# A change to a kernel

A Trainium2 kernel in raw Bass. Each change is traced through the code before it is run; then its result is given, and at the end why.

## The inputs

From the reference program:

~~~python
D_MODEL = 1024
BATCH = 1
SEQ = 512
DEPTH = 1
D_MIX = 2 * D_MODEL
D_CONV = D_MIX // 2
D_LRU = D_MIX - D_CONV
CONV_GROUPS = 8
LRU_HEADS = 8
LRU_HEAD_DIM = D_LRU // LRU_HEADS
CONV_KERNEL = 31
SHORT_CONV = 4
LRU_C = 8.0
D_IN = 3 * D_CONV + 2 * D_LRU
EPS = 1e-6
N_META = 16
GRID_W = 64
Q_BLOCK = 128
ROPE_THETA = 10000.0
MLA_HEADS = 4
Q_LORA = 256
KV_LORA = 128
NOPE_DIM = 128
ROPE_DIM = 64
V_DIM = 128
QK_DIM = NOPE_DIM + ROPE_DIM
GQA_HEADS = 4
GQA_KV_HEADS = 2
GQA_DIM = 128
AXIAL_HALF = GQA_DIM // 2
MLA_WIDTH = MLA_HEADS * V_DIM
GQA_WIDTH = GQA_HEADS * GQA_DIM
MIX_WIDTH = MLA_WIDTH + GQA_WIDTH
IN_SPLITS = (Q_LORA, KV_LORA, ROPE_DIM, GQA_HEADS * GQA_DIM, GQA_KV_HEADS * GQA_DIM, GQA_KV_HEADS * GQA_DIM)
IN_COLS = sum(IN_SPLITS)
IN_OFFSETS = tuple(int(o) for o in np.cumsum(IN_SPLITS)[:-1])
N_EXPERTS = 32
TOP_K = 4
D_FF = D_MODEL
SWIGLU_LIMIT = 7.0
SWIGLU_ALPHA = 1.702
RMS_EPS = 1e-6
LN_EPS = 1e-5
DEEPNORM_ALPHA = (2.0 * DEPTH) ** 0.25
def setup_inputs(seed=0):
    out = dict(first_inputs(seed))
    for name, value in second_inputs(seed + 1).items():
        if name != "x":
            out[name + "_2"] = value
    return out
def setup_inputs(seed=0):
    import zlib
    import numpy as np
    out = dict(_drawn_inputs(seed))
    spreads = {}
    factors = {'dw_b': 4.444,
     'cln_b': 6.888,
     'pw2_b': 3.803,
     'br': 8.0,
     'bi': 4.67,
     'g_q_a_2': 4.67,
     'g_q_gqa_2': 5.606,
     'g_k_gqa_2': 5.089,
     'b_router_2': 3.538,
     'b_gate_up_2': 8.0,
     'b_down_2': 6.41,
     'ln2_b_2': 2.853}
    for name, (base, spread) in spreads.items():
        noise = np.random.default_rng([zlib.crc32(name.encode()), seed]).standard_normal(out[name].shape)
        drawn = base * np.exp(spread * noise) if base else spread * noise
        out[name] = __import__('jax').numpy.asarray(drawn.astype(out[name].dtype))
    for name, factor in factors.items():
        out[name] = (out[name] * factor).astype(out[name].dtype)
    return out
~~~

## The kernel

This version passes the check below. Parts that the changes do not touch are left out, as marked.

~~~python
from contextlib import ExitStack
import math
import concourse.bass as bass
from concourse import mybir
F32 = mybir.dt.float32
F32R = mybir.dt.float32r
I32 = mybir.dt.int32
U32 = mybir.dt.uint32
ALU = mybir.AluOpType
ACT = mybir.ActivationFunctionType
AX = mybir.AxisListType
P = 128
D = 1024
KD = D // P
T = 512
TC = T // P
# ... lines 17 to 24 left out
E = 32
TOPK = 4
# ... lines 27 to 30 left out
NONE = 4096.0
ITEMS = 64
BLOCKS = E * 4
# ... lines 34 to 43 left out
for _name, _n in (("ident", P), ("ones", P), ("mean", P), ("before", P), ("iota", P), ("over_e", 96), ("over_t", 96),
                  ("dst", 16), ("part1", 1), ("tok", TC), ("eps6", 1), ("eps5", 1), ("hln2", 1), ("tiny", 1), ("one", 1)):
# ... lines 46 to 79 left out
class Steps:
    def __init__(self, eng, sem):
        self.eng, self.sem, self.n = eng, sem, 0
    def go(self, ins):
        self.n += 1
        ins.then_inc(self.sem, 1)
    def wait(self):
        self.eng.wait_ge(self.sem, self.n)
    def link(self, ins):
        self.go(ins)
        self.wait()
def program(nc, a, out, h1_dram, y_dram):
    slot_rows = nc.dram_tensor("slot_rows", (P * BLOCKS, 2), F32, kind="Internal").ap()
    slot_blocks = slot_rows.rearrange("(p b) w -> p b w", b=BLOCKS)
    with ExitStack() as ctx:
        sems = {}
        def sig(name):
            if name not in sems:
                sems[name] = ctx.enter_context(nc.semaphore(name))
            return sems[name]
        def sb(name, shape, dt=F32):
            return ctx.enter_context(nc.sbuf_tensor(name, shape, dt))
        ps = ctx.enter_context(nc.psum_tensor("ps", [P, 8, 512], F32))
# ... lines 103 to 117 left out
        with nc.sbuf_tensor("arena_head", [P, R_FROM], F32):
            with nc.sbuf_tensor("arena_r", [P, R_TO - R_FROM], F32R) as arena_r:
                pass
        FILL_AT = ARENA - 842
# ... lines 122 to 129 left out
        def cst(name, lo=0, hi=None, p=P):
            o, n = CONST[name]
            return const[0:p, o + lo:o + (n if hi is None else hi)]
# ... lines 133 to 161 left out
        fill = arena[:, FILL_AT:FILL_AT + 2 * BLOCKS].rearrange("p (b w) -> p b w", w=2)
        fill_i = arena[:, FILL_AT:FILL_AT + 2 * BLOCKS].bitcast(I32).rearrange("p (b w) -> p b w", w=2)
# ... lines 164 to 235 left out
        h1 = h
# ... lines 237 to 251 left out
        gT = m3.take(T, of=arena_r)
# ... lines 253 to 267 left out
        gates = m3.take(TC, TOPK)
        dcur = m3.take(TC, 2)
        cum3 = m3.take(E)
        oh1 = gsig[:, 0, :].rearrange("p (t n) -> p t n", t=TC)
# ... lines 272 to 297 left out
        spare, ln_shift = col("spare", 1), col("ln_shift", TC)
# ... lines 299 to 302 left out
        idx_first = sb("idx_first", [P, 2], I32)
        slot_first = sb("slot_first", [P, 2])
        idx_g, idx_s, gate_s = slots[:, 0:1].bitcast(I32), slots[:, 2:3].bitcast(I32), slots[:, 3:4]
        pair_rows = slots[:, 4:36].rearrange("p (j w) -> p j w", w=2)
        pair_rows_i = slots[:, 4:36].bitcast(I32).rearrange("p (j w) -> p j w", w=2)
        row_at = sb("row_at", [P, TC * TOPK], I32)
        bint = sb("bint", [1, ITEMS], I32)
        eint = sb("eint", [1, ITEMS], I32)
        nint = sb("nint", [1, 1], I32)
# ... lines 312 to 314 left out
        ONE = cst("one")
        IDENT = cst("ident")
# ... lines 317 to 360 left out
        def both_rows(tt, e):
            ident = cst("ident")
            return tt(eo[:], ident[:, bass.ds(e, 1)].to_broadcast([P, P]), ident[:, bass.ds(e + E, 1)].to_broadcast([P, P]),
# ... lines 364 to 422 left out
        def _(sp):
# ... lines 424 to 489 left out
            with sp.Fori(1, n_items) as i:
                e = sp.value_load(eint[0:1, bass.ds(i, 1)], min_val=0, max_val=E - 1)
                for j in range(EXPERT_TILES):
                    before = (i - 1) if j < SLOTS else i
                    wait_alone(sp, sig("lo_ready"), sp.to_reg(before * PAIRS + (LEAD + (j - SLOTS) % EXPERT_TILES + 1)))
# ... lines 495 to 497 left out
            for t in range(TC):
                sp.dma_start(ybuf[t], y_dram[t * P:(t + 1) * P, :]).then_inc(sig(f"side{t}_in"), 16)
# ... lines 500 to 507 left out
        def _(pool):
# ... lines 509 to 528 left out
            for k in range(KD):
                G.tensor_scalar(crep[:, k, :], cst("ones"), c_act[:, k:k + 1], None, ALU.mult).then_inc(sig("crep"), 1)
# ... lines 531 to 533 left out
            pool.wait_ge(sig("slots_made"), 2)
# ... lines 535 to 554 left out
            pool.dma_start(tab[:, 0:TC, :], a["tab"][0:T, :].rearrange("(t p) n -> p t n", p=P)).then_inc(sig("tab_in"), 16)
            pool.dma_start(tab[0:META, TC, :], a["tab"][T:L, :]).then_inc(sig("tab_in"), 16)
            load_rows(qk_rows[:], "g_qk", 2 * P + E, sig("rows2_in"))
            pool.wait_ge(sig("o_taken"), 8 * TC)
            pool.dma_start(wrouter, a["w_router_2"].rearrange("(k p) e -> p k e", p=P)).then_inc(sig("router_in"), 16)
            load_rows(ln_rows[:, 0, :], "ln1_g", D, sig("ln_rows_in"))
            load_rows(ln_rows[:, 1, :], "ln1_b", D, sig("ln_rows_in"))
            for q in range(2):
                pool.dma_start(bgu_raw[q * E:(q + 1) * E, :], a["b_gate_up_2"][:, :]).then_inc(sig("bgu_in"), 16)
            nc.gpsimd.memset(bgu_raw[2 * E:, :], 0.0).then_inc(sig("pads_zero"), 1)
            pool.wait_ge(sig("pads_zero"), 3)
            for q in range(3):
                pool.dma_start(bdown_raw[q * E:(q + 1) * E, :], a["b_down_2"][:, :]).then_inc(sig("bias_in"), 16)
            nc.gpsimd.memset(bdown_raw[3 * E:, :], 0.0).then_inc(sig("pads_zero"), 1)
            pool.wait_ge(sig("pads_zero"), 4)
            nc.gpsimd.memset(xe, 0.0).then_inc(sig("pads_zero"), 1)
            pool.wait_ge(sig("pads_zero"), 5)
            pool.wait_ge(sig("o_used"), 5)
            nc.gpsimd.memset(gm4[:, :, 3 * E:], 0.0).then_inc(sig("pads_zero"), 1)
            for t in range(TC):
                pool.wait_ge(sig("h1_ready"), t + 1)
# ... lines 576 to 588 stand in the diff
                                             bounds_check=last_token, oob_is_err=False).then_inc(sig("gathered"), 16)
            def store_pairs(lo, hi):
                for j in range(lo, hi):
                    nc.gpsimd.indirect_dma_start(out=slot_rows, out_offset=bass.IndirectOffsetOnAxis(row_at[:, j:j + 1], 0), in_=pair_rows[:, j, :],
                                                 in_offset=None, bounds_check=last_slot, oob_is_err=True).then_inc(sig("slots_stored"), 16)
            pool.wait_ge(sig("idx0_ready"), 1)
            gather(idx_first[:, 0:1])
            pool.wait_ge(sig("oh_ready"), 1)
            by_k = lambda x: x.rearrange("p (t k) e -> p t k e", t=TC)
            pst.link(G.tensor_tensor(by_k(mkt), by_k(mk), posm.rearrange("p t (o e) -> p t o e", o=1).to_broadcast([P, TC, TOPK, E]), ALU.mult))
            for n in (16, 8, 4, 2):
                pst.link(G.tensor_tensor(mkt[:, :, 0:n], mkt[:, :, 0:n], mkt[:, :, n:2 * n], ALU.add))
            pst.link(G.tensor_tensor(place, mkt[:, :, 0], mkt[:, :, 1], ALU.add))
            pst.link(G.tensor_scalar(over, place, float(P), None, ALU.is_ge))
            for x in (2 * P, 3 * P):
                pst.link(G.tensor_scalar(over_x, place, float(x), None, ALU.is_ge))
                pst.link(G.tensor_tensor(over, over, over_x, ALU.add))
            pst.link(G.tensor_scalar(place, place, float(BLOCKS), None, ALU.mult))
            pst.link(G.tensor_scalar(over, over, float(1 - P * BLOCKS), None, ALU.mult))
            pst.link(G.tensor_tensor(place, place, over, ALU.add))
            pst.link(G.tensor_scalar(over, if4, 4.0, None, ALU.mult))
            pst.link(G.tensor_tensor(place, place, over, ALU.add))
            pst.link(G.tensor_copy(row_at[:], place))
            pool.wait_ge(sig("slots_made"), 3)
            store_pairs(0, 2)
            pool.wait_ge(sig("idx0_ready"), 4)
            pool.wait_ge(sig("xt_ps"), 2)
            gather(idx_first[:, 1:2])
            store_pairs(2, 8)
            pool.wait_ge(sig("y_ready"), 1)
            pool.wait_ge(sig("idx0_ready"), 3)
            pool.dma_start(slot_s, slot_first[:]).then_inc(sig("slot_s_in"), 16)
            pool.wait_ge(sig("hi_used"), SPLITS + 11)
            both_rows(nc.gpsimd.tensor_tensor, 1)
            store_pairs(8, TC * TOPK)
            pool.wait_ge(sig("list_ready"), 3)
# ... lines 625 to 633 stand in the diff
                    b = pool.value_load(bint[0:1, bass.ds(item, 1)], min_val=0, max_val=BLOCKS - 1)
                    pool.dma_start(dst.rearrange("p (o w) -> p o w", o=1), slot_blocks[:, bass.ds(b, 1), :]).then_inc(signal, 16)
                wait_alone(pool, sig("xt_ps"), pool.to_reg(m * 2 + 2))
                wait_alone(pool, sig("slot_g_in"), pool.to_reg(m * 16))
                gather(idx_g)
                wait_alone(pool, sig("y_ready"), pool.to_reg(m + 1))
                scatter()
                wait_alone(pool, sig("gathered"), pool.to_reg(m * 16 + 32))
                load_slots(slot_g, m + 2, sig("slot_g_in"))
                wait_alone(pool, sig("scattered"), pool.to_reg(m * 16))
                load_slots(slot_s, m, sig("slot_s_in"))
                wait_alone(pool, sig("hi_used"), pool.to_reg(m * CHUNKS + (SPLITS + 11)))
                e = pool.value_load(eint[0:1, bass.ds(m + 1, 1)], min_val=0, max_val=E - 1)
                both_rows(nc.gpsimd.tensor_tensor, e)
            nc.gpsimd.memset(mark[:, 0:1], 0.0).then_inc(sig("rows_added"), 1)
            wait_alone(pool, sig("gathered"), n_items * 16 + 16)
            wait_alone(pool, sig("slot_g_in"), n_items * 16)
            pool.wait_ge(sig("ln_rows_in"), 64)
            for t in range(TC - 1):
                pool.wait_ge(sig("ln2_normed"), t + 1)
                nc.gpsimd.tensor_tensor(ybuf[t], ybuf[t], ln_rows[:, 1, :], ALU.add).then_inc(sig("out_ready"), 1)
        @block.tensor
        def _(pe):
# ... lines 657 to 666 left out
            def channel_mean(pe):
                pe.wait_ge(sig("gates_taken"), 16)
                for k in range(KD):
                    pe.wait_ge(sig("conv"), k + 1)
                    i = nc.tensor.matmul(ps[:, 4, :], cst("mean"), vc[:, k, :], start=(k == 0), stop=(k == KD - 1))
                i.then_inc(sig("mod_cols"), 1)
            def channel_var(pe):
                for k in range(KD):
                    pe.wait_ge(sig("v_act"), k + 1)
                    i = nc.tensor.matmul(ps[:, 5, :], cst("mean"), v_tmp[:, k, :], start=(k == 0), stop=(k == KD - 1))
# ... lines 677 to 738 left out
            def item_index(one, bank):
                for c in range(TC):
                    i = mm(ps[:, bank, 0:2], one[:, c, :], dcur[:, c, :], start=(c == 0), stop=(c == TC - 1))
                i.then_inc(sig("idx_ps"), 1)
# ... lines 743 to 745 left out
                return i
            def experts(pe):
                def running(lo, hi, lhs, cols, start, stop):
                    return mm(ps[:, 3 if lo < TC else 2, lo % TC * E:(lo % TC + hi - lo) * E], cst(lhs), cols, start=start, stop=stop)
                every = routed.rearrange("p t e -> p (t e)")
                pe.wait_ge(sig("masks"), TC)
                running(0, 3, "before", every[:, 0:3 * E], True, False)
                running(1, 3, "ones", every[:, 0:2 * E], False, False)
                running(2, 3, "ones", every[:, 0:E], False, True)
                running(3, 4, "ones", cum3, True, False)
                pe.wait_ge(sig("masks"), TC + 1)
                running(3, 4, "before", routed[:, 3, :], False, True).then_inc(sig("lists_ps"), 1)
                running(4, 5, "ones", cum3, True, False)
                running(4, 5, "ones", routed[:, 3, :], False, True).then_inc(sig("lists_ps"), 1)
                pe.wait_ge(sig("masks"), TC + 2)
                pe.wait_ge(sig("pads_zero"), 6)
                for c in range(TC):
                    i = nc.tensor.transpose(ps[:, 5, c * P:(c + 1) * P], gm4[:, c, :], IDENT)
                    if c < 2:
                        i.then_inc(sig(("hi_used", "lo_used")[c]), (SPLITS, SPLITS // 2)[c])
# ... lines 766 to 774 stand in the diff
                pe.wait_ge(sig("over_ready"), 2)
# ... lines 776 to 781 stand in the diff
                n_items = pe.value_load(nint[0:1, 0:1], min_val=E, max_val=E + 16)
                with pe.Fori(0, n_items) as i:
                    def product(c, banks, lhs, k, x_, w_, start, stop):
                        w = split[:, w_, c % SPLITS, :]
                        for q in range(2):
                            m = mm(ps[:, banks + q, :], lhs[:, x_, k, :], w[:, q * 512:(q + 1) * 512], start=start, stop=stop)
                        return m
                    def pair(p, banks, lhs, k, start, stop):
                        for n_ in range(2):
                            c = 2 * p + n_
                            pe.wait_ge(sig("hi_ready"), i * CHUNKS + (c + 1))
                            product(c, banks, lhs, k + n_, 0, 0, start and n_ == 0, False)
                            if p == 10 and n_ == 0:
                                pe.wait_ge(sig("at_lo"), i * 2 + 4)
                            product(c, banks, lhs, k + n_, 1, 0, False, False).then_inc(sig("hi_used"), 1)
                            if p == 9 and n_ == 0:
                                turns_within()
                        pe.wait_ge(sig("lo_ready"), i * PAIRS + (LEAD + p + 1))
                        product(2 * p, banks, lhs, k, 0, 1, False, False)
                        product(2 * p + 1, banks, lhs, k + 1, 0, 1, False, stop).then_inc(sig("lo_used"), 1)
                    def turns_within():
                        pe.wait_ge(sig("act_ready"), i * 2 + 2)
                        turn(actv[:, 512:1024], 6).then_inc(sig("at_ps"), 1)
                        pe.wait_ge(sig("gathered"), i * 16 + 32)
                        turn(xe[:, 0:512], 7).then_inc(sig("xt_ps"), 1)
                        turn(xe[:, 512:1024], 1).then_inc(sig("xt_ps"), 1)
                    pe.wait_ge(sig("xt_lo"), i * 2 + 2)
                    for half in range(2):
# ... lines 810 to 815 stand in the diff
                                    pe.wait_ge(sig("eo_ready"), i + 1)
                                for q in range(2):
                                    mm(ps[:, 2 * half + q, :], eo[:], bgu[:, half * D + q * 512:half * D + (q + 1) * 512], start=False, stop=False)
                            if half == 1 and p == 2:
                                pe.wait_ge(sig("act_ready"), i * 2 + 1)
                                turn(actv[:, 0:512], 6).then_inc(sig("at_ps"), 1)
                            pair(4 * half + p, 2 * half, xTs, 2 * p, p == 0, p == 3)
                    pe.wait_ge(sig("y_ready"), i + 1)
                    for p in range(4):
                        if p == 0:
                            pe.wait_ge(sig("at_lo"), i * 2 + 3)
                        if p == 2:
                            pe.wait_ge(sig("at_hi"), i * 2 + 2)
                        pair(8 + p, 4, aTs, 2 * p, p == 0, p == 3)
                def shares(t):
                    for q in range(2):
                        mm(ps[:, SUM_BANK[t] + q, :], gT[:, t * P:(t + 1) * P], bdown[:, q * 512:(q + 1) * 512], start=True, stop=False)
                def rows_so_far(t, lo, hi):
                    pe.wait_ge(sig(f"side{t}_in"), 16 * (2 * N_MOD // 4 + 1))
                    for q in range(lo, hi):
                        mm(ps[:, SUM_BANK[t] + q, :], IDENT, ybuf[t][:, q * 512:(q + 1) * 512], start=False, stop=False)
# ... lines 837 to 843 left out
                pe.wait_ge(sig("oh_ready"), 3)
# ... lines 845 to 973 left out
            def turn_h(i):
# ... lines 975 to 983 left out
                for k in range(KD):
                    dst = ps[:, b, k * META:(k + 1) * META] if t == TC else ps[:, b + k // 4, (k % 4) * P:(k % 4 + 1) * P]
                    m = nc.tensor.transpose(dst, h[0:r, t, k * P:(k + 1) * P], cst("ident", 0, r, r))
# ... lines 987 to 1008 left out
            def turn_a(o):
# ... lines 1010 to 1014 left out
                for j in range(4):
# ... lines 1016 to 1018 left out
                    i = nc.tensor.transpose(ps[:, 0, j * P:j * P + r], src, cst("ident", 0, r, r))
                i.then_inc(sig("turned_ps"), 1)
            def turn_heads(t, n_, src, bank, first):
# ... lines 1022 to 1027 left out
                for j in range(n_):
                    i = nc.tensor.transpose(ps[:, bank, j * P:j * P + r], src[0:r, j * P:(j + 1) * P], cst("ident", 0, r, r))
# ... lines 1030 to 1118 left out
            def turn_h1(t):
                pe.wait_ge(sig("h1_ready"), t + 1)
                for k in range(KD):
                    i = nc.tensor.transpose(ps[:, OUT_BANK[t] + k // 4, (k % 4) * P:(k % 4 + 1) * P], h1[:, t, k * P:(k + 1) * P], IDENT)
# ... lines 1123 to 1159 left out
        def _(act):
# ... lines 1161 to 1174 left out
            st.link(A(rep[:, 0, :], ps[:, 4, :], ACT.Ln, bias=cst("eps6")))
            A(rep[:, 1, :], rep[:, 0, :], ACT.Exp, scale=-0.5).then_inc(sig("rstd"), 1)
            def lru_act(j):
# ... lines 1178 to 1187 left out
                st.go(A(s, r, ACT.Tanh, scale=rate[:, j:j + 1]))
# ... lines 1189 to 1192 left out
                st.link(A(r, s, ACT.Ln, bias=cst("tiny")))
                A(s, s, ACT.Ln, bias=ONE).then_inc(sig("logs"), 1)
                act.wait_ge(sig("logd"), j + 1)
                A(r, r, ACT.Exp, scale=0.5, bias=cst("hln2")).then_inc(sig("mult"), 1)
# ... lines 1197 to 1261 left out
            st.link(A(rep[:, 0, :], ps[:, 5, :], ACT.Ln, bias=cst("eps6")))
# ... lines 1263 to 1305 left out
            def z_rstd(unit):
# ... lines 1307 to 1309 left out
                st.link(A(z_ln[:, c_], z_ss[:, c_], ACT.Ln, scale=1.0 / P, bias=cst("eps6")))
                A(z_ss[:, c_], z_ln[:, c_], ACT.Exp, scale=-0.5).then_inc(sig("z_rstd"), 1)
            def a_out(o):
# ... lines 1313 to 1316 left out
                if t < TC:
                    for k in range(2):
                        st.go(A(qanT[:, k, tk], ps[:, 0, k * P:(k + 1) * P], ACT.Copy, scale=ch("g_q_a", k)))
# ... lines 1320 to 1429 left out
            def o_scale(t):
# ... lines 1431 to 1434 left out
                st.link(A(o_ln[:, c_], o_ss[:, c_], ACT.Ln, scale=1.0 / 512, bias=cst("eps6")))
# ... lines 1436 to 1440 left out
            def h1_rstd(t):
                act.wait_ge(sig("ln_var"), t + 1)
                st.link(A(ln_ln[:, t:t + 1], bn_mv[:, t, 1:2], ACT.Ln, bias=cst("eps5")))
# ... lines 1444 to 1472 left out
            h1_rstd(1)
            h1_out(0)
            h1_rstd(2)
            h1_out(1)
            h1_out(2)
            h1_rstd(3)
            def gate_exp(t):
                act.wait_ge(sig("best"), t + 1)
                A(gates[:, t, :], v8[:, t, 0:TOPK], ACT.Exp, bias=nv0[:, t:t + 1], accum_out=gsum[:, t:t + 1]).then_inc(sig("gate_exp"), 1)
            for t in range(TC - 1):
                gate_exp(t)
            h1_out(3)
            gate_exp(TC - 1)
            act.wait_ge(sig("gate_exp"), TC)
            A(unused, ONE, ACT.Sigmoid)
            act.wait_ge(sig("turned_gates"), 1)
            A(gT, ps[:, 5, :], ACT.Copy).then_inc(sig("gT"), 1)
            def high(x, q, bank, signal):
                A(x[:, 0, 4 * q:4 * q + 4, :], ps[:, bank, :].rearrange("p (k n) -> p k n", k=4), ACT.Copy).then_inc(signal, 1)
            for q in range(2):
                act.wait_ge(sig("xt_ps"), q + 1)
                high(xTs, q, 7 - 6 * q, sig("xt_hi"))
            act.wait_ge(sig("list_ready"), 1)
            n_items = act.value_load(nint[0:1, 0:1], min_val=E, max_val=E + 16)
            def output(n):
                act.wait_ge(sig("lo_used"), n * PAIRS + SPLITS // 2)
                act.wait_ge(sig("slot_s_in"), n * 16 + 16)
                A(ysb, ps[:, 4:6, :].rearrange("p a b -> p (a b)"), ACT.Copy, scale=gate_s[:]).then_inc(sig("y_ready"), 1)
            with act.Fori(0, n_items) as i:
                def split_high(lo, hi):
                    for c in range(lo, hi):
                        if c % 2 == 0:
                            j = c // 2
                            act.wait_ge(tile_ready[j % SLOTS], i * 32 + 16 * (loads_before[j % SLOTS] + j // SLOTS + 1))
                        act.wait_ge(sig("hi_used"), i * CHUNKS + (c + 1))
                        if c % 2 == 0:
                            act.wait_ge(sig("lo_ready"), i * PAIRS + (c // 2 + 1))
                        A(split[:, 0, c % SPLITS, :], chunk(c), ACT.Copy).then_inc(sig("hi_ready"), 1)
                def sigmoid(half):
                    act.wait_ge(sig("lo_used"), i * PAIRS + (4 * (half + 1) + SPLITS // 2))
                    gu = ps[:, 2 * half:2 * half + 2, :].rearrange("p b (n o) -> p (b n) o", o=2)
                    A(glu[:, half, :], gu[:, :, 0], ACT.Relu, scale=-1.0, bias=top).then_inc(sig("glu_ready"), 1)
                    act.wait_ge(sig("glu_ready"), i * 2 + (half + 1))
                    A(gsig[:, half, :], glu[:, half, :], ACT.Sigmoid, scale=-SWALPHA, bias=sig_top).then_inc(sig("gsig_ready"), 1)
                split_high(0, 4)
                output(i)
# ... lines 1519 to 1547 left out
        def _(dve):
# ... lines 1549 to 1576 left out
            def scaled(lo, hi):
                for k in range(lo, hi):
                    st.go(V.tensor_tensor(hT[:, k, :], hT[:, k, :], rep[:, 1, :], ALU.mult))
            def channel_gain(g):
                c_ = slice(4 * g, 4 * g + 4)
                dve.wait_ge(sig("mod_cols"), g + 1)
                st.go(V.tensor_tensor(shift[:, c_], ps[:, 5 + g, 0:4], ch("mod_b", 4 * g, 4), ALU.add))
                st.link(V.tensor_tensor(gain[:, c_], ps[:, 5 + g, 4:8], ch("mod_b", 8 + 4 * g, 4), ALU.add))
                V.scalar_tensor_tensor(gain[:, c_], gain[:, c_], 1.0, ch("norm_g", 4 * g, 4), ALU.add, ALU.mult).then_inc(sig("vectors"), 1)
            def rest_of(lo, hi):
                for k in range(lo, hi):
                    dve.wait_ge(sig("hT_hi"), k + 1)
                    V.tensor_tensor(hT_low[k], hT[:, k, :], hT_hi[k], ALU.subtract).then_inc(sig("hT_low"), 1)
# ... lines 1590 to 1610 left out
            def one_tap(j, bank):
# ... lines 1612 to 1633 left out
                else:
                    st.go(i)
# ... lines 1636 to 1643 left out
            def weights_low(s):
                dve.wait_ge(sig("w_hi"), split_count(s))
                split_free(dve, s)
                c_ = slice(0, split_wide(s))
                hi, lo = split_parts(s)
                V.tensor_tensor(lo[:, c_], tile(ring_tile(s))[:, c_], hi[:, c_], ALU.subtract).then_inc(sig("w_lo"), 1)
            def lru_vec(j):
                r, ig, s, al = (lru[:, q, :] for q in range(4))
                dve.wait_ge(sig("logs"), j + 1)
                V.tensor_tensor(r, r, s, ALU.subtract).then_inc(sig("logd"), 1)
                st.link(V.tensor_tensor(ig, ig, xs[:, j % 2, :], ALU.mult))
                dve.wait_ge(sig("mult"), j + 1)
                dve.wait_ge(sig("a_ready"), j + 1)
                st.link(V.tensor_tensor(ig, ig, r, ALU.mult))
                V.tensor_tensor_scan(s, al, ig, 0.0, ALU.mult, ALU.add).then_inc(sig("scan"), 1)
                dve.wait_ge(sig("scan"), j + 1)
                if j == 4:
                    dve.wait_ge(sig("tap_added"), ADDED[KD])
                V.tensor_tensor(ylru[:, j, :], s, lsil[:, j % 2, :], ALU.mult).then_inc(sig("ylru"), 1)
            dve.wait_ge(sig("pads_zero"), 2)
            rest_of(1, 4)
# ... lines 1665 to 1672 stand in the diff
                if n < 16:
                    dve.wait_ge(sig("u_ready"), 2 * n + 2)
                    dve.wait_ge(sig("u_sig"), n + 1)
                if n < KD:
                    V.tensor_tensor(v[:, n, TAPS - 1:], ps[:, b, :], sgt[:, n % 2, :], ALU.mult).then_inc(sig("u_taken"), 1)
                    if n >= 5:
                        weights_low(n + 2 - N_IN)
                    conv_taps((13, 14, 14, 18, 18, 14, 14, 12)[n], n, n < KD - 1)
                elif n < 16:
                    j = n - 8
                    dve.wait_ge(sig("xs_begun"), j + 1)
                    if j >= 2:
                        dve.wait_ge(sig("ylru"), j - 1)
                    V.tensor_tensor(lsil[:, j % 2, :], ps[:, b + 1, :], sgt[:, n % 2, :], ALU.mult).then_inc(sig("u_taken"), 1)
                    x_ = xs[:, j % 2, :]
                    at = 0
                    for q in range(1, STAPS):
                        if q >= 2:
                            conv_taps(1)
                            dve.wait_ge(sig("dve_step"), at)
                        i = V.scalar_tensor_tensor(x_, lxb[:, j % 2, q:q + T], ch("sc_w", j * STAPS + q), x_, ALU.mult, ALU.add)
                        if q < STAPS - 1:
                            st.go(i)
# ... lines 1696 to 1702 left out
                else:
# ... lines 1704 to 1710 left out
                    if n == 19:
                        dve.wait_ge(sig("mod_cols"), 3)
                        for k in range(KD):
                            V.tensor_tensor(vc[:, k, :], vc[:, k, :], ps[:, 4, :], ALU.subtract).then_inc(sig("v_pass"), 1)
# ... lines 1715 to 1722 left out
                        for k in range(KD):
                            dve.wait_ge(sig("v_act"), 2 * KD + k + 1)
                            V.tensor_tensor(vc_lo[k], vc[:, k, :], vc_hi[k], ALU.subtract).then_inc(sig("v_pass"), 1)
# ... lines 1726 to 1728 left out
                    st.go(V.tensor_tensor(scs[:, c, :], ps[:, b, :], lsil[:, n % 2, :], ALU.mult))
# ... lines 1730 to 1732 left out
            for k in range(4, KD):
                dve.wait_ge(sig("parts_hi"), k - 3)
                V.tensor_tensor(ylru_lo[k], ylru[:, k, :], ylru_hi[k], ALU.subtract).then_inc(sig("parts"), 1)
# ... lines 1736 to 1740 left out
            for n in range(N_PW2):
# ... lines 1742 to 1744 left out
                for m in (2 * n, 2 * n + 1):
                    dve.wait_ge(sig("parts_hi"), 4 + m + 1)
                    V.tensor_tensor(scs_lo[m], scs[:, m, :], scs_hi[m], ALU.subtract).then_inc(sig("parts"), 1)
                weights_low(n + 2)
            for k in range(4):
                dve.wait_ge(sig("parts_hi"), 4 + KD + k + 1)
                V.tensor_tensor(ylru_lo[k], ylru[:, k, :], ylru_hi[k], ALU.subtract).then_inc(sig("parts"), 1)
# ... lines 1752 to 1764 left out
            for t in range(TC):
                dve.wait_ge(sig("x2"), t + 1)
                st.go(V.tensor_tensor(h_half[:, t, :], x2[:, t, 0:512], rows1[:, 0, 0:512], ALU.mult))
            st.wait()
            for t in range(TC):
                st.go(V.bn_stats(bn_part[:, t, 0:6], h_half[:, t, :]))
            for s in range(N_PW2 + 6, N_PW2 + N_OUT):
                weights_low(s)
            def norm_stats(t):
# ... lines 1774 to 1781 left out
                for q in range(1 if t < TC else 0, 2):
                    st.go(V.bn_stats(bn_part[0:r, t, 6 * q:6 * q + 6], h[0:r, t, q * 512:(q + 1) * 512]))
# ... lines 1784 to 1792 left out
            def norm_apply(i):
                t = ORDER[i]
                r = rows_of(t)
                for q in range(2):
                    c_ = slice(q * 512, (q + 1) * 512)
                    src = h_half[:, t, :] if q == 0 and t < TC else h[0:r, t, c_]
                    st.go(V.scalar_tensor_tensor(h[0:r, t, c_], src, bn_mv[0:r, t, 0:1], rows1[0:r, 1, c_], ALU.subtract, ALU.mult))
# ... lines 1800 to 1802 left out
            def h_low(i):
                t = ORDER[i]
                for q in range(2):
                    dve.wait_ge(sig("hT2"), max(2 * i + q + 1, 2))
                    V.tensor_tensor(hz[t][:, 1, 4 * q:4 * q + 4, :], turned_h(i, q), hz[t][:, 0, 4 * q:4 * q + 4, :], ALU.subtract).then_inc(sig("hT_lo"), 1)
# ... lines 1808 to 1845 left out
            def rotate(dst1, dst2, x1, x2_, cos, sin, t1, t2, signal=None):
                st.go(V.tensor_tensor(t1, x1, cos, ALU.mult))
                st.link(V.tensor_tensor(t2, x2_, sin, ALU.mult))
                st.link(V.tensor_tensor(dst1, t1, t2, ALU.subtract))
                st.go(V.tensor_tensor(t1, x1, sin, ALU.mult))
# ... lines 1851 to 1856 left out
            def rotate_a(o):
# ... lines 1858 to 1862 left out
                if t < TC:
                    st.go(V.tensor_scalar(zA[0:r, t, 0:256], zA[0:r, t, 0:256], ss[0:r, t, 0:1], None, ALU.mult))
                st.go(V.tensor_scalar(zA[0:r, t, 256:384], zA[0:r, t, 256:384], ss[0:r, t, 2:3], None, ALU.mult))
# ... lines 1866 to 1870 left out
            def rotate_heads(unit):
# ... lines 1872 to 1876 left out
                for q in range(n_):
                    st.go(V.scalar_tensor_tensor(z[0:r, t, q * P:(q + 1) * P], z[0:r, t, q * P:(q + 1) * P], ss[0:r, t, 3 + at + q:4 + at + q],
# ... lines 1879 to 1884 left out
                cc = tab[0:r, t, 64:128].rearrange("p (o a n) -> p o a n", o=1, a=2).to_broadcast([r, n_, 2, 32])
                sn = tab[0:r, t, 128:192].rearrange("p (o a n) -> p o a n", o=1, a=2).to_broadcast([r, n_, 2, 32])
# ... lines 1887 to 1898 left out
            def lo_of(low_, ps_, high_):
                V.tensor_tensor(low_, ps_, high_, ALU.subtract).then_inc(sig("qk_lo"), 1)
# ... lines 1901 to 1909 left out
            def kg_low(t):
                r = rows_of(t)
                dve.wait_ge(sig("turned"), AT_C + t + 1)
                for g in range(2):
                    i = V.tensor_tensor(kgT_lo[g][:, t * P:t * P + r], ps[:, 2 + t % 2, g * P:g * P + r], kgT[:, g, t * P:t * P + r], ALU.subtract)
# ... lines 1915 to 1921 left out
            def qp_low(t):
                dve.wait_ge(sig("qkn"), QP_DONE[t])
                for first, part in qpT[t]:
                    lower = part[ROPE:P]
                    i = V.tensor_tensor(lower, rope_ps(t, first, part)[ROPE:P], lower, ALU.subtract)
                i.then_inc(sig("qk_lo"), 1)
            def rotate_qp(t):
# ... lines 1929 to 1931 left out
                c1 = tab[:, t, 0:32].rearrange("p (o n) -> p o n", o=1).to_broadcast([P, HM, 32])
                s1 = tab[:, t, 32:64].rearrange("p (o n) -> p o n", o=1).to_broadcast([P, HM, 32])
                t1 = rope[:, 0:128].rearrange("p (h n) -> p h n", h=HM)
                t2 = rope2[:, 0:128].rearrange("p (h n) -> p h n", h=HM)
                both = lambda x: x.rearrange("p h (o n) -> p h o n", o=1).to_broadcast([P, HM, 2, 32])
                st.go(V.tensor_tensor(t1, qv[:, :, 0, :], c1, ALU.mult))
# ... lines 1938 to 1940 left out
                st.link(V.tensor_tensor(dv[:, :, :, 0, :], both(t1), both(t2), ALU.subtract))
                st.go(V.tensor_tensor(t1, qv[:, :, 0, :], s1, ALU.mult))
# ... lines 1943 to 2007 left out
            def mix_low(i):
# ... lines 2009 to 2014 left out
                V.scalar_tensor_tensor(lo[:, c_], tile(T_O + n)[:, c_], ch("g_o", 4 * (n // 2) + kk), hi[:, c_], ALU.mult, ALU.subtract).then_inc(sig("w_lo"), 1)
# ... lines 2016 to 2021 left out
            def oT_low(t):
                for q in range(2):
                    dve.wait_ge(sig("oT"), 2 * t + q + 1)
                    V.tensor_tensor(oT[t][:, 1, 4 * q:4 * q + 4, :], ps[:, TURN_BANK[t] + q, :].rearrange("p (k n) -> p k n", k=4),
                                    oT[t][:, 0, 4 * q:4 * q + 4, :], ALU.subtract).then_inc(sig("oT_lo"), 1)
# ... lines 2027 to 2046 left out
            V.tensor_tensor(bgu[E:2 * E, :], bgu_raw[E:2 * E, :], bgu[E:2 * E, :], ALU.subtract).then_inc(sig("bgu_lo"), 1)
            V.tensor_tensor(bdown[2 * E:3 * E, :], bdown_raw[2 * E:3 * E, :], bdown[2 * E:3 * E, :], ALU.subtract).then_inc(sig("bgu_lo"), 1)
            def h1_norm(t):
                dve.wait_ge(sig("o_used"), (2, 3, 4, 6)[t])
                for half in range(2):
                    c_ = slice(half * 512, (half + 1) * 512)
                    st.go(V.scalar_tensor_tensor(h1[:, t, c_], h[:, t, c_], ALPHA, ps[:, OUT_BANK[t] + half, :], ALU.mult, ALU.add))
                st.wait()
                for q in range(2):
                    st.go(V.bn_stats(bn_part[:, t, 6 * q:6 * q + 6], h1[:, t, q * 512:(q + 1) * 512]))
# ... lines 2057 to 2061 left out
                st.link(V.scalar_tensor_tensor(h1[:, t, :], h1[:, t, :], bn_mv[:, t, 0:1], ln_rows[:, 0, :], ALU.subtract, ALU.mult))
                dve.wait_ge(sig("ln_rstd"), t + 1)
                V.scalar_tensor_tensor(h1[:, t, :], h1[:, t, :], ln_rstd[:, t:t + 1], ln_rows[:, 1, :], ALU.mult, ALU.add).then_inc(sig("h1_ready"), 1)
            def spread(x, n):
                return x.rearrange("p (m o) -> p m o", o=1).to_broadcast([P, x.shape[1], n])
            def over_k(x, n):
                return x.rearrange("p (t k) e -> p t e k", t=n)
            def choose(t):
# ... lines 2070 to 2076 left out
                st.link(V.tensor_tensor(mk[:, k_, :], cst("iota", 0, E).rearrange("p (o e) -> p o e", o=1).to_broadcast([P, TOPK, E]),
                                        spread(if4[:, k_], E), ALU.is_equal))
                V.tensor_reduce(routed[:, t:t + 1, :], over_k(mk[:, k_, :], 1), AX.X, ALU.add).then_inc(sig("masks"), 1)
            def gates_of(lo, hi):
                n, k_ = hi - lo, slice(TOPK * lo, TOPK * hi)
                dve.wait_ge(sig("gate_exp"), hi)
                st.link(V.reciprocal(gsum[:, lo:hi], gsum[:, lo:hi]))
                st.link(V.scalar_tensor_tensor(gates[:, lo:hi, :], gates[:, lo:hi, :], 1.0 / ALPHA, spread(gsum[:, lo:hi], TOPK), ALU.mult, ALU.mult))
                st.link(V.tensor_tensor(mkt[:, k_, :], mk[:, k_, :], spread(gates[:, lo:hi, :].rearrange("p t k -> p (t k)"), E), ALU.mult))
                st.link(V.tensor_reduce(gmat[:, lo:hi, :], over_k(mkt[:, k_, :], n), AX.X, ALU.add))
                return V.tensor_copy(gm4[:, lo:hi, E:3 * E].rearrange("p t (o e) -> p t o e", o=2),
                                     gmat[:, lo:hi, :].rearrange("p t (o e) -> p t o e", o=1).to_broadcast([P, n, 2, E]))
            def one_hot(dst, expert):
                V.tensor_tensor(dst, cst("iota").rearrange("p (o e) -> p o e", o=1).to_broadcast([P, TC, P]),
                                posm[:, :, expert:expert + 1].to_broadcast([P, TC, P]), ALU.is_equal).then_inc(sig("oh_ready"), 1)
            def low(x, q, bank, signal):
                V.tensor_tensor(x[:, 1, 4 * q:4 * q + 4, :], ps[:, bank, :].rearrange("p (k n) -> p k n", k=4),
                                x[:, 0, 4 * q:4 * q + 4, :], ALU.subtract).then_inc(signal, 1)
            for t in range(TC - 1):
                h1_norm(t)
            dve.wait_ge(sig("o_used"), 5)
            choose(0)
            h1_norm(TC - 1)
            for t in range(1, TC - 1):
                choose(t)
            dve.wait_ge(sig("masks"), TC - 1)
            st.link(V.tensor_tensor(cum3, routed[:, 0, :], routed[:, 1, :], ALU.add))
# ... lines 2104 to 2110 stand in the diff
            st.link(V.tensor_scalar(over_b, cst("over_t"), 1.0 / P, NONE / P, ALU.mult, ALU.add))
            st.go(V.scalar_tensor_tensor(over_b, cst("over_e"), 4.0, over_b, ALU.mult, ALU.add))
            st.go(V.memset(sig_top, SWALPHA * LIMIT))
            st.go(V.tensor_copy(eint[0:1, 0:E], cst("iota", 0, E)[0:1, :]))
            st.go(V.tensor_scalar(bint[0:1, 0:E], cst("iota", 0, E)[0:1, :], 4.0, None, ALU.mult))
            V.memset(glu[:, 0, 0:1], 0.0).then_inc(sig("lin_ready"), 2)
            V.memset(glu[:, 1, 0:1], 0.0).then_inc(sig("at_lo"), 2)
            both_rows(V.tensor_tensor, 0)
            V.memset(mark[:, 1:2], 0.0).then_inc(sig("lo_ready"), LEAD)
            st.wait()
            choose(TC - 1)
            gates_of(TC - 1, TC).then_inc(sig("masks"), 1)
            dve.wait_ge(sig("masks"), TC + 2)
            st.go(V.tensor_copy(dcur[:, :, 1], gm4[:, :, 0]))
            dve.wait_ge(sig("lists_ps"), 1)
# ... lines 2126 to 2148 stand in the diff
            st.link(V.tensor_tensor(ftmp, feq, over_b, ALU.mult))
# ... lines 2150 to 2158 stand in the diff
            dve.wait_ge(sig("lin_ready"), 2)
            dve.wait_ge(sig("at_lo"), 2)
            dve.wait_ge(sig("list_ready"), 1)
            n_items = dve.value_load(nint[0:1, 0:1], min_val=E, max_val=E + 16)
            with dve.Fori(0, n_items) as i:
                def split_low(p):
                    s_ = slice(2 * p % SPLITS, 2 * p % SPLITS + 2)
                    dve.wait_ge(sig("hi_ready"), i * CHUNKS + (2 * p + 2))
                    dve.wait_ge(sig("lo_used"), i * PAIRS + (p + 1))
                    V.tensor_tensor(split[:, 1, s_, :].rearrange("p a b -> p (a b)"), chunk_pair(p),
                                    split[:, 0, s_, :].rearrange("p a b -> p (a b)"), ALU.subtract).then_inc(sig("lo_ready"), 1)
                def clip_linear(half):
                    dve.wait_ge(sig("glu_ready"), i * 2 + (half + 1))
                    gu = ps[:, 2 * half:2 * half + 2, :].rearrange("p b (n o) -> p (b n) o", o=2)
                    V.tensor_scalar(actv[:, half * 512:(half + 1) * 512], gu[:, :, 1], LIMIT, -LIMIT, ALU.min, ALU.max)
                def gate_part(half):
                    gu = ps[:, 2 * half:2 * half + 2, :].rearrange("p b (n o) -> p (b n) o", o=2)
                    dve.wait_ge(sig("gsig_ready"), i * 2 + (half + 1))
                    V.scalar_tensor_tensor(gsig[:, half, :], gu[:, :, 0], LIMIT, gsig[:, half, :], ALU.min, ALU.mult).then_inc(sig("lin_ready"), 1)
                def activation(half):
# ... lines 2179 to 2207 left out
            for t in range(TC):
                i = V.tensor_scalar(oh_last[:, t, :], cst("iota"), float(t * P), last_rows, ALU.add, ALU.is_equal)
            i.then_inc(sig("oh_ready"), 1)
            wait_alone(dve, sig("y_ready"), n_items + 1)
            V.scalar_tensor_tensor(y_last[1], ps[:, 4:6, :].rearrange("p a b -> p (a b)"), gate_s[:], y_last[0], ALU.mult, ALU.subtract).then_inc(sig("y_ready"), 1)
            def last_stats(t):
                dve.wait_ge(sig("sum_ps"), t + 1)
                for q in range(2):
                    st.go(V.bn_stats(bn_part[:, t, 6 * q:6 * q + 6], ps[:, SUM_BANK[t] + q, :]))
                st.wait()
                V.bn_aggr(bn_mv[:, t, :], bn_part[:, t, :]).then_inc(sig("ln_var"), 1)
            def last_gain(t):
                sums = ps[:, SUM_BANK[t]:SUM_BANK[t] + 2, :].rearrange("p a b -> p (a b)")
                dve.wait_ge(sig("ln_var"), TC + t + 1)
                V.scalar_tensor_tensor(ybuf[t], sums, bn_mv[:, t, 0:1], ln_rows[:, 0, :], ALU.subtract, ALU.mult).then_inc(sig("ln2_vec"), 1)
# ... lines 2223 to 2243 left out
def _constants():
# ... lines 2245 to 2251 left out
    put("ones", 1.0)
# ... lines 2253 to 2256 left out
    put("over_t", (np.tile([1, 2, 3], E) * P - NONE)[None, :])
    t, k = np.divmod(np.arange(16), TOPK)
    put("dst", k[None, :] * T + t[None, :] * P + p[:, None] - NONE)
    put("part1", p[:, None] + 1)
    put("tok", np.arange(TC)[None, :] * P + p[:, None])
# ... lines 2262 to 2267 left out
def kernel(**inputs):
# ... lines 2269 to 2300 left out
    y_dram = nc.dram_tensor("y_rows", (TOPK * T, D), F32, kind="Internal").ap()
    out = nc.dram_tensor("out_0", (T, D), F32, kind="ExternalOutput").ap()
    program(nc, a, out, h1_dram, y_dram)
    r = run_bass_kernel_spmd(nc, [feeds], core_ids=[0])
    return r.results[0]["out_0"].reshape(1, T, D)
~~~

## The check

Each version is built for the chip and then run in the instruction-level simulator with its race detector on. The run must end, and the outputs must be finite and agree with the reference within bounds. A version can fail by a data race, a semaphore race, a deadlock, NaN or inf, wrong values, a read of memory that it has not written, or a refusal by the build. The simulator fills memory that was never written with NaN and refuses most reads of bytes that still belong to an earlier tile.

## Change 1, to the kernel above

~~~diff
--- before.py
+++ after.py
@@ -576,13 +576,11 @@
                 pool.dma_start(h1_dram[t * P:(t + 1) * P, :], h1[:, t, :]).then_inc(sig("h1_stored"), 16)
             for t in range(TC):
                 pool.dma_start(y_dram[t * P:(t + 1) * P, :], h1[:, t, :]).then_inc(sig("y_begun"), 16)
-            pool.dma_start(y_dram[T:T + P, :], h1[:, 0, :]).then_inc(sig("y_begun"), 16)
             load_rows(ln_rows[:, 0, :], "ln2_g", D, sig("ln_rows_in"))
             load_rows(ln_rows[:, 1, :], "ln2_b", D, sig("ln_rows_in"))
             pool.wait_ge(sig("pads_zero"), 6)
             pool.wait_ge(sig("h1_stored"), 16 * TC)
             last_token = pool.to_reg(T - 1)
-            last_row = pool.to_reg(T + P - 1)
             last_slot = pool.to_reg(P * BLOCKS - 1)
             def gather(rows):
                 nc.gpsimd.indirect_dma_start(out=xe, out_offset=None, in_=h1_dram, in_offset=bass.IndirectOffsetOnAxis(rows, 0),
@@ -625,9 +623,9 @@
             n_items = pool.value_load(nint[0:1, 0:1], min_val=E, max_val=E + 16)
             def scatter():
                 nc.gpsimd.indirect_dma_start(out=y_dram, out_offset=bass.IndirectOffsetOnAxis(idx_s, 0), in_=ysb, in_offset=None,
-                                             bounds_check=last_row, oob_is_err=True, compute_op=ALU.add).then_inc(sig("scattered"), 16)
+                                             bounds_check=last_token, oob_is_err=False, compute_op=ALU.add).then_inc(sig("scattered"), 16)
             pool.wait_ge(sig("slots_stored"), 16 * (TC * TOPK + 1))
-            pool.wait_ge(sig("y_begun"), 16 * (TC + 1))
+            pool.wait_ge(sig("y_begun"), 16 * TC)
             pool.dma_start(slot_g.rearrange("p (o w) -> p o w", o=1), slot_blocks[:, 8:9, :]).then_inc(sig("slot_g_in"), 16)
             with pool.Fori(1, n_items) as m:
                 def load_slots(dst, item, signal):
@@ -766,9 +764,7 @@
                 i.then_inc(sig("turned_gates"), 1)
                 pe.wait_ge(sig("oh_ready"), 1)
                 item_index(oh, 7)
-                pe.wait_ge(sig("oh_ready"), 2)
-                item_index(oh1, 1)
-                pe.wait_ge(sig("idx0_ready"), 4)
+                pe.wait_ge(sig("idx0_ready"), 3)
                 pe.wait_ge(sig("gathered"), 16)
                 turn(xe[:, 0:512], 7).then_inc(sig("xt_ps"), 1)
                 turn(xe[:, 512:1024], 1).then_inc(sig("xt_ps"), 1)
@@ -776,6 +772,8 @@
                 for q in range(2):
                     i = mm(ps[:, 3, q * E:(q + 1) * E], evb[0:E, q, :], cst("ident", 0, E, E), start=True, stop=True)
                 i.then_inc(sig("lists_ps"), 1)
+                pe.wait_ge(sig("oh_ready"), 2)
+                item_index(oh1, 6)
                 pe.wait_ge(sig("gT"), 2)
                 pe.wait_ge(sig("bgu_lo"), 2)
                 pe.wait_ge(sig("list_ready"), 1)
@@ -810,6 +808,7 @@
                         pe.wait_ge(sig("lin_ready"), i * 2 + (half + 1))
                         if half == 1:
                             pe.wait_ge(sig("list_ready"), 3)
+                            pe.wait_ge(sig("idx0_ready"), 4)
                         for p in range(4):
                             if p == 1:
                                 if half == 0:
@@ -1665,8 +1664,7 @@
             weights_low(-N_INR)
             rest_of(4, KD)
             weights_low(-N_INR + 1)
-            V.tensor_scalar(fill_i[:, :, 0], cst("tok", TC - 1, TC).to_broadcast([P, BLOCKS]), float(P), None,
-                            ALU.add).then_inc(sig("slots_made"), 1)
+            V.tensor_scalar(fill_i[:, :, 0], cst("ones", 0, BLOCKS), NONE, None, ALU.mult).then_inc(sig("slots_made"), 1)
             V.memset(fill[:, :, 1], 0.0).then_inc(sig("slots_made"), 1)
             for n in range(N_IN):
                 b = 2 * (n % 2)
@@ -2104,7 +2102,6 @@
             V.tensor_tensor(cum3, cum3, routed[:, 2, :], ALU.add).then_inc(sig("masks"), 1)
             st.go(gates_of(0, TC - 1))
             st.go(V.tensor_scalar(dcur[:, :, 0], cst("tok"), -NONE, None, ALU.add))
-            st.go(V.tensor_scalar(spare, cst("tok", TC - 1, TC), float(P), None, ALU.add))
             st.go(V.tensor_copy(pair_rows_i[:, :, 0].rearrange("p (t k) -> p t k", t=TC), spread(cst("tok"), TOPK)))
             st.go(V.memset(top, LIMIT))
             st.go(V.memset(eps5y, EPS_LN2 / ALPHA ** 2))
@@ -2126,23 +2123,18 @@
             st.link(V.scalar_tensor_tensor(posm.rearrange("p t e -> p (t e)"), ps[:, 3, 0:TC * E], 1.0, routed.rearrange("p t e -> p (t e)"), ALU.add, ALU.mult))
             st.link(V.tensor_scalar(posm, posm, -1.0, None, ALU.add))
             one_hot(oh, 0)
-            one_hot(oh1, 1)
             dve.wait_ge(sig("lists_ps"), 2)
             for t in range(3):
                 st.go(V.tensor_scalar(flags[:, :, t], ps[:, 2, 0:E], float(P * (t + 1)), None, ALU.is_gt))
             dve.wait_ge(sig("idx_ps"), 1)
             V.tensor_scalar(idx_first[:, 0:1], ps[:, 7, 0:1], NONE, None, ALU.add).then_inc(sig("idx0_ready"), 1)
-            V.tensor_scalar(slot_first[:, 0:1].bitcast(I32), ps[:, 7, 0:1], NONE, spare, ALU.add, ALU.min).then_inc(sig("idx0_ready"), 1)
+            V.tensor_scalar(slot_first[:, 0:1].bitcast(I32), ps[:, 7, 0:1], NONE, None, ALU.add).then_inc(sig("idx0_ready"), 1)
             V.tensor_copy(slot_first[:, 1:2], ps[:, 7, 1:2]).then_inc(sig("idx0_ready"), 1)
+            V.tensor_copy(pair_rows[:, :, 1], gates.rearrange("p t k -> p (t k)")).then_inc(sig("slots_made"), 1)
             st.wait()
             fl = flags.rearrange("p e t -> p (e t)")
             st.link(V.tensor_tensor_scan(fsum, cst("ones", 0, 96), fl, 0.0, ALU.mult, ALU.add))
             V.tensor_scalar(nint[0:1, :], fsum[0:1, 95:96], float(E), None, ALU.add).then_inc(sig("list_ready"), 1)
-            V.tensor_copy(pair_rows[:, :, 1], gates.rearrange("p t k -> p (t k)")).then_inc(sig("slots_made"), 1)
-            dve.wait_ge(sig("gT"), 1)
-            V.tensor_tensor(gT[E:2 * E, :], ps[E:2 * E, 5, :], gT[E:2 * E, :], ALU.subtract).then_inc(sig("gT"), 1)
-            dve.wait_ge(sig("idx_ps"), 2)
-            V.tensor_scalar(idx_first[:, 1:2], ps[:, 1, 0:1], NONE, None, ALU.add).then_inc(sig("idx0_ready"), 1)
             st.link(V.scalar_tensor_tensor(feq, fsum, cst("part1"), fl, ALU.is_equal, ALU.mult))
             st.link(V.tensor_tensor(ftmp, feq, cst("over_e"), ALU.mult))
             st.link(V.tensor_reduce(ev, ftmp, AX.X, ALU.add))
@@ -2150,9 +2142,14 @@
             st.link(V.tensor_reduce(bv, ftmp, AX.X, ALU.add))
             for q, x in enumerate((ev, bv)):
                 V.tensor_scalar(evb[:, q, :], cst("ones"), x, None, ALU.mult).then_inc(sig("over_ready"), 1)
+            one_hot(oh1, 1)
+            dve.wait_ge(sig("gT"), 1)
+            V.tensor_tensor(gT[E:2 * E, :], ps[E:2 * E, 5, :], gT[E:2 * E, :], ALU.subtract).then_inc(sig("gT"), 1)
             for q in range(2):
                 dve.wait_ge(sig("xt_hi"), q + 1)
                 low(xTs, q, 7 - 6 * q, sig("xt_lo"))
+            dve.wait_ge(sig("idx_ps"), 2)
+            V.tensor_scalar(idx_first[:, 1:2], ps[:, 6, 0:1], NONE, None, ALU.add).then_inc(sig("idx0_ready"), 1)
             dve.wait_ge(sig("lists_ps"), 3)
             V.tensor_copy(eint[0:1, E:], ps[0:1, 3, 0:E]).then_inc(sig("list_ready"), 1)
             V.tensor_copy(bint[0:1, E:], ps[0:1, 3, E:2 * E]).then_inc(sig("list_ready"), 1)
~~~

### Trace

1. The hunks, in order.
 - Pool prologue: the store of `h1[:, 0, :]` to `y_dram[T:T + P]` and the register `last_row` go (`y_begun`, `y_dram`).
 - `scatter()`: the bound becomes `last_token`, `oob_is_err=False`; the `y_begun` wait drops from 16*5=80 to 16*4=64.
 - PE: `item_index(oh1, 1)` and its `oh_ready` 2 wait leave; the `idx0_ready` wait before the xe turns drops from 4 to 3.
 - PE: `oh_ready` 2 and `item_index(oh1, 6)` arrive after the `evb` matmuls (bank 3).
 - PE loop, half 1: `idx0_ready` 4 is added.
 - DVE: `fill_i[:, :, 0]` becomes ones*NONE.
 - DVE: the `spare` write goes.
 - DVE: `one_hot(oh1, 1)`, the `gT` low part and `idx_first[:, 1:2]` move later; the `pair_rows` gate copy moves earlier; `slot_first` loses its min with `spare`.

2. Removed row block. Can anything still reach rows T..T+127 of `y_dram`? The old fill was tok(3)+128 = 512+p, an in-bounds dummy row. The new fill is 4096, and the first item's `slot_first` holds 0+4096 where no token matched. The bound is T-1=511, so every non-token is beyond it and is dropped because `oob_is_err=False`. Real rows 0..511 pass. Within one item a token occurs once, so the accumulate has unique destinations, as the Trainium skill's DMA page requires; the dropped entries write nothing. The printed final loads read only `y_dram[t * P:(t + 1) * P]`. The dummy rows are no longer needed.

3. Does a skipped row still let `scattered` reach 16? `gather` already runs with indices of 4096 (`idx_first`) and 512+p (the old fill) under `bounds_check=last_token, oob_is_err=False`, and `gathered` counts 16 for each. The Trainium skill does not say whether an accumulating form differs. No printed line suggests a refusal.

4. `y_begun`: four stores of 16 give 64, and the wait is 16*TC=64. All increments are needed to reach it, so no partial completion satisfies it. The scatter still follows every initial store. `last_row` has no other printed use; `last_rows` is another name.

5. Operands of the fill: `cst("ones", 0, BLOCKS)` is [P,128] since "ones" has P columns and BLOCKS is 32*4=128; `fill_i[:, :, 0]` is [P,128]. 1.0*4096 converts to int 4096 exactly. The source sits in `const`, as `cst("tok")` did; its load lies in left-out lines. Gather sees 4096 > 511, skipping as it did for 512+p. `xe` is zeroed by memset first, so skipped rows are finite. Fill gates stay 0.

6. `oh_last` compares iota+t*128 (0..511) with `last_rows`. Both 4096 and the old 512+p match nothing. The lines forming `last_rows` are left out.

7. `spare`: its printed write and its single printed read (the min) are both gone. Left-out lines may name it; nothing printed but its allocation does.

8. `idx0_ready`. DVE increments in order: `idx_first[:, 0:1]` gives 1, the `slot_first` index 2, its gate 3, `idx_first[:, 1:2]` 4. Pool waits 1, 4, then 3; PE waits 3, then 4. Is 3 enough for the turns into banks 7 and 1? All three reads of bank 7 are increments 1 to 3. Bank 1 no longer carries an index, so its removed read needs no guard; its older users precede `lists_ps`/`oh_ready`, and the old `item_index(oh1, 1)` wrote bank 1 with no wait on `idx0_ready` either. Banks 7 and 1 are covered.

9. Bank 6. Writer: `item_index(oh1, 6)`, columns 0:2, start at c=0, stop at c=3. Reader: `idx_first[:, 1:2]` after `idx_ps` 2. The next printed writer is `turn(actv[:, 0:512], 6)` at half 1, p 2. Could it overtake the DVE read? The new `idx0_ready` 4 wait stands at the start of half 1, before p=0, and 4 fires only after that read. Trips i=1 and last pass it at once, since the value stays 4. Earlier users of bank 6 are the h1/router stages; their results pass through `choose(3)`, and PE waited `masks` TC+2. The exact logits bank is left out.

10. `oh1` is in `gsig[:, 0, :]`. ACT writes there in `sigmoid(0)`, after `lo_used` from loop matmuls, issued after `item_index(oh1, 6)`. The Trainium skill's TensorE page has matmuls complete in program order, so PE's read is finished. DVE's write of oh1 precedes `oh_ready` 2, which PE waits on.
 Question: does the later oh1 write land on `evb`, which PE may be reading? Previously `evb` was written only after `idx_ps` 2, so an alias would once have been harmless. The allocation of `evb`, `feq`, `ev` is left out, so this stays unproved either way.
 `posm` must still hold at the later write: Pool's printed chain writes `mkt`, `place`, `over`, `over_x` and `row_at` after `oh_ready` 1, which also fired before the old oh1 write, so Pool already ran beside it.

11. Deadlock trace. DVE: `idx_ps` 1 needs `oh_ready` 1 only. PE: item_index(oh,7), then `idx0_ready` 3, then `gathered` 16, from Pool's first gather after `idx0_ready` 1. PE turns give `xt_ps` 2, then needs `over_ready` 2, which DVE raises without waiting on PE beyond `lists_ps` 2 and `idx_ps` 1. PE then issues `lists_ps` 3 and waits `oh_ready` 2, which DVE gives right after `evb`. DVE waits `gT` 1: ACT needs only `turned_gates`. DVE waits `xt_hi` 1, 2: ACT follows `xt_ps`. DVE waits `idx_ps` 2, which PE gives with no further wait. Then `idx0_ready` 4 releases Pool's second gather, whose `xt_ps` 2 keeps `xe` from being overwritten early. PE waits `gT` 2, raised before those lows. No cycle remains.

12. Moved `gT` low: it reads bank 5; the loop's first write to banks 4 and 5 is later than PE's `gT` 2. Bank 3: `evb` matmuls write after `over_ready` 2, long after the linked `posm` read; half 1 still waits `list_ready` 3. Bank 1 in half 0 is guarded by `xt_lo` 2.

13. Moved `pair_rows` copy: `gates` is final, as `gates_of(TC-1, TC)` linked the scaling and DVE waited `masks` TC+2. Pool waits `slots_made` 3, and that increment is still the third. The integer column was closed by the earlier `st.wait()`. Firing sooner only lets Pool store sooner.

14. Weighing. No printed line shows a fault. The riskiest new access is the transient use of bank 6, closed by the added `pe.wait_ge(sig("idx0_ready"), 4)`; the residual doubts are the unseen aliases around `oh1` and the accumulate with skipped rows. If either bit, a race would come first. The forecast is that the version passes.

Verdict before the run: it passes the check (chance of passing: 80 in 100).

### Result

The version failed with a data race.

~~~text
PsumBankConflict: PSUM bank conflict (core 0): Activation READ(ps) and the earlier DVE READ(ps) both use PSUM bank 5, partitions 32-63, and nothing orders them: the earlier instruction is DVE instruction #976 and engine Activation is only synchronized with DVE instructions through #967.
Prior Instruction I-7950 : DVE TensorTensor wait:S[gT]>=1 out=[dt.float32r@arena_r_set+836688:[[25504, 32], [1, 512]]] in=[dt.float32@ps_set+133632:[[4096, 32], [1, 512]], dt.float32r@arena_r_set+836688:[[25504, 32], [1, 512]]] op=AluOpType.subtract  update:S[gT]++1
Current Instruction I-5766 : ACT Activation wait:S[slot_s_in]>=R[Activation_tmp_5763] out=[dt.float32@arena_set+1024:[[29760, 128], [1, 1024]]] in=[dt.float32@ps_set+2048:[[4096, 128], [1, 1024]], 0, dt.float32@slots_set+3:[[36, 128], [1, 1]], 0] func=ActivationFunctionType.Copy  update:S[y_ready]++1
~~~

## Trying a fix

DVE #976 is the `gT[E:2 * E]` subtraction, which reads bank 5 on partitions 32-63; the ACT instruction is `output(0)`, a copy of `ps[:, 4:6, :]` on all partitions. Before the change that subtraction preceded the `idx0_ready` 4 increment, PE awaited 4 before the `xe` turns, and ACT awaited their `xt_ps`. Now PE awaits only 3 and the subtraction follows `evb` and `one_hot(oh1, 1)`, so that chain ends before it. The first trip's `lo_used` and `slot_s_in` waits add no order. Step 12 weighed only PE's writes to bank 5. ACT needs its own wait. `gT` 2 would order this pair; `idx0_ready` 4, raised later by DVE, also puts the moved `item_index(oh1, 6)` reads before ACT's loop, as before the change, without holding up PE's turns.

~~~diff
--- before.py
+++ after.py
@@ -1493,4 +1493,5 @@
                 high(xTs, q, 7 - 6 * q, sig("xt_hi"))
             act.wait_ge(sig("list_ready"), 1)
+            act.wait_ge(sig("idx0_ready"), 4)
             n_items = act.value_load(nint[0:1, 0:1], min_val=E, max_val=E + 16)
             def output(n):
~~~

ACT now enters its loop only after DVE's moved bank 5 read and bank 6 read. The wait closes no cycle: DVE needs `gT` 1 and `xt_hi` 2, which ACT has raised already, and `idx_ps` 2, which PE gives before its loop. The semaphore stays at 4, so its printed count is complete. The remaining risk is a fault the first one hid, in an alias of left-out buffers or in the accumulating scatter with skipped rows. Chance of passing: 82 in 100.

The patched version passed the check.

The run confirms that the wait closes the reported race without a deadlock; it does not cover a chip, where the patched version was not run. The patch cures the fault but over-orders: by the printed lines `gT` 2 would have sufficed for the reported pair, and ACT's first splits and first `output` now also wait for the `xTs` lows and `idx_first[:, 1:2]`. That the first trip's `slot_s_in` wait adds no order rests on a left-out increment: Pool's printed load into `slot_s` follows `y_ready` 1, which the printed code first raises in `output(0)` itself. The message bears this out, since it finds ACT synchronized with DVE only through #967.

## Why change 1 failed

Two engines in one PSUM bank and quadrant must be ordered, reads against reads included, as the Trainium skill's PSUM page has it. Before the change `xt_ps` carried that order from `idx0_ready` 4 through PE to ACT. On a chip an overlap would raise `PSUM_COLLISION` and mostly return wrong data; whether these reads would overlap there was not run.

The trace in hindsight. Steps 8 and 12 fell short by what they left out; what they say of the banks they name holds. Step 8 asked "Is 3 enough for the turns into banks 7 and 1?" and tested `idx0_ready` 4 only as a guard of the banks being turned. It never listed what else DVE had finished by that increment, nor which engines inherited this through `xt_ps`.

Step 12 checked the moved subtraction only against PE's later writes and never looked for ACT's users of bank 5. The printed `output(n)` reads `ps[:, 4:6, :]`. The `lo_ready` waits in `split_high(0, 4)` do not help: on the first trip they need only counts 1 and 2, which DVE's early memset that adds `LEAD` supplies if `LEAD` is at least 2. Its value is left out, but with less the wait for 2 would need DVE's loop, which follows the subtraction, and the reported pair would have been ordered.

Step 14's "No printed line shows a fault" was therefore false: both reads of bank 5 are printed. It weighed bank 6, unseen aliases and the accumulate with skipped rows, and so missed the real risk. Step 11's deadlock trace and step 9's closing of bank 6 agree with the printed lines.

To carry over. When a wait is lowered or an instruction moves past an increment, list every earlier access that the old wait ordered, also for engines that inherit it through a second semaphore. For PSUM, include pairs of reads by two engines in one bank and quadrant.
